# A change to a kernel

A Trainium2 kernel in Tile. Each change is traced through the code before it is run; then its result is given, and at the end why.

## The inputs

From the reference program:

~~~python
D_MODEL = 1024
BATCH = 1
SEQ = 256
DEPTH = 2
N_EVEN = (DEPTH + 1) // 2
N_ODD = DEPTH // 2
N_SUB = 3
D_FF = 2816
EPS = 1e-6
POOL_WINDOWS = (2, 4, 8, 16)
POOL_GROUPS = len(POOL_WINDOWS)
POOL_WIDTH = D_MODEL // 2
POOL_GROUP_DIM = POOL_WIDTH // POOL_GROUPS
DIFF_HEADS = 4
DIFF_HEAD_DIM = 64
DIFF_V_DIM = 2 * DIFF_HEAD_DIM
DIFF_QK_WIDTH = DIFF_HEADS * 2 * DIFF_HEAD_DIM
DIFF_WIDTH = DIFF_HEADS * DIFF_V_DIM
Q_BLOCK = 128
EVEN_IN = POOL_WIDTH + 2 * DIFF_QK_WIDTH + DIFF_WIDTH
EVEN_MIX = POOL_WIDTH + DIFF_WIDTH
MLSTM_HEADS = 4
MLSTM_QK_DIM = 128
MLSTM_V_DIM = 256
MLSTM_CHUNK = 128
MLSTM_QK_WIDTH = MLSTM_HEADS * MLSTM_QK_DIM
MLSTM_V_WIDTH = MLSTM_HEADS * MLSTM_V_DIM
ODD_IN = 2 * MLSTM_QK_WIDTH + 2 * MLSTM_V_WIDTH + 2 * MLSTM_HEADS
ODD_MIX = MLSTM_V_WIDTH
kernel_name = "hybrid_pool_diffattn_mlstm_macaron_adaln"
~~~

The reference program's inputs, by name, type and shape:

~~~text
x: float32 [1, 256, 1024]
c: float32 [1, 1024]
w_mod: float32 [2, 1024, 9216]
b_mod: float32 [2, 9216]
norm_g: float32 [2, 3, 1024]
w_ffn_gate: float32 [2, 2, 1024, 2816]
w_ffn_up: float32 [2, 2, 1024, 2816]
w_ffn_down: float32 [2, 2, 2816, 1024]
w_in_even: float32 [1, 1024, 2048]
w_pool: float32 [1, 4, 128, 128]
pool_scale: float32 [1, 512]
diff_lambda: float32 [1, 4, 64]
diff_subln_g: float32 [1, 128]
w_out_even: float32 [1, 1024, 1024]
w_in_odd: float32 [1, 1024, 3080]
b_gates_odd: float32 [1, 2, 4]
mlstm_norm_g: float32 [1, 1024]
w_out_odd: float32 [1, 1024, 1024]
final_g: float32 [1024]
~~~

## The kernel

This version passes the check below.

~~~python
from contextlib import ExitStack
import concourse.bass as bass
import concourse.tile as tile
from concourse import mybir
from concourse.masks import make_identity
from concourse._compat import with_exitstack
F32 = mybir.dt.float32
F32R = mybir.dt.float32r
AF = mybir.ActivationFunctionType
ALU = mybir.AluOpType
AX = mybir.AxisListType
P = 128
D = 1024
T = 256
KT = D // P
FF = 2816
NF = FF // P
DEPTH = 2
NSUB = 3
EPS = 1e-6
NEG = -1.0e30
CHUNK_UNITS = 16
HALF_UNITS = 8
WINDOWS = (2, 4, 8, 16)
LAMBDA_INIT = 0.2
NH = 4
XC = T + 2
def _blocks(text):
    return [(v[0], int(v[1])) for v in text.split()]
EVEN_IN_ORDER = _blocks("q0 k0 v0 q1 k1 v1 q2 k2 v2 q3 k3 v3 u3 u2 u1 u0")
EVEN_OFF = {"u": 0, "q": 4, "k": 8, "v": 12}
EVEN_OUT_K = (4, 5, 6, 3, 2, 7, 1, 0)
ODD_IN_ORDER = _blocks("k0 q0 v0 v1 k1 q1 v2 v3 k2 q2 v4 v5 k3 q3 v6 v7 o0 o1 o2 o3 o4 o5 o6 o7")
ODD_OFF = {"q": 0, "k": 4, "v": 8, "o": 16}
NSTART = 8
NEARLY = 5
CONST_BASE = 16512
RAW_PHASE, HIGH_PHASE, LOW_PHASE = 128, 448, 192
SKIP = 192
START_BLOCKS = [(f, i) for f in range(NSTART) for i in range(2)]
PACK, PACK2 = {}, {}
def _lay(d, items):
    o = 0
    for n, w in items:
        d[n] = (o, o + w)
        o += w
    return o
NPACK = _lay(PACK, (("norm_g", 48), ("final_g", 8), ("b_mod", 144), ("pool_scale", 4), ("subln_g", 1),
                    ("mlstm_g", 8), ("b_gates", 1)))
NPACK2 = _lay(PACK2, (("w_gates", 64), ("w_pool", 512), ("lam", 256)))
def sweep(blocks, ks, group=2, late=1):
    blocks, ks = list(blocks), list(ks)
    for b in blocks[:group]:
        for k in ks[:-late]:
            yield b, k
    for k in ks[-late:]:
        for b in blocks[:group]:
            yield b, k
    for b in blocks[group:]:
        for k in ks:
            yield b, k
def ffn_blocks():
    return [(f, i) for f in range(NF) for i in range(2)]
def ffn_sweep(first):
    if not first:
        yield from sweep(ffn_blocks(), range(KT))
        return
    for k in range(KT):
        for b in START_BLOCKS:
            yield b, k
    for b in ffn_blocks()[len(START_BLOCKS):]:
        for k in range(KT):
            yield b, k
def weight_units():
    units = []
    for l in range(DEPTH):
        for s in range(2):
            units += [((("gate", "up")[i], l, s), k, f) for (f, i), k in ffn_sweep(l == 0 and s == 0)]
            units += [(("down", l, s), f, n) for n, f in sweep(range(KT), range(NF))]
            if s == 1:
                continue
            if l % 2 == 0:
                units += [(("in_even", l // 2), k, EVEN_OFF[a] + i) for (a, i), k in sweep(EVEN_IN_ORDER, range(KT))]
                units += [(("out_even", l // 2), k, n) for n, k in sweep(range(KT), EVEN_OUT_K, 3, 2)]
            else:
                units += [(("in_odd", l // 2), k, ODD_OFF[a] + i) for (a, i), k in sweep(ODD_IN_ORDER, range(KT))]
                units += [(("out_odd", l // 2), k, n) for n, k in sweep(range(KT), range(KT), 4, 2)]
    return units
def mod_order():
    out = []
    for g in range(0, DEPTH * NSUB * 3, 3):
        norm = [(g + w) * KT + k for k in range(KT) for w in range(2)]
        out += norm
        if g:
            out[-2 * KT:-2 * KT] = [(g - 1) * KT + k for k in range(KT)]
    return out + [(DEPTH * NSUB * 3 - 1) * KT + k for k in range(KT)]
MOD_POINTS = ((8, 8), (41, 32), (72, 44), (104, 56), (124, 68), (145, 72))
def mod_schedule(nchunks):
    out = []
    for j in range(nchunks):
        v = 8.0 if j <= MOD_POINTS[0][0] else 72.0
        for (a, va), (b, vb) in zip(MOD_POINTS, MOD_POINTS[1:]):
            if a < j <= b:
                v = va + (vb - va) * (j - a) / (b - a)
        out.append(int(v + 1e-9))
    return out
@with_exitstack
def trunk_kernel(ctx: ExitStack, tc: tile.TileContext, xT, crow, pack, pack2, wst, mst, outT):
    nc = tc.nc
    nchunks = wst.shape[0]
    const = ctx.enter_context(tc.tile_pool(name="const", bufs=1))
    raw_pool = ctx.enter_context(tc.tile_pool(name="raw", bufs=5))
    wh_pool = ctx.enter_context(tc.tile_pool(name="wh", bufs=4))
    wl_pool = ctx.enter_context(tc.tile_pool(name="wl", bufs=4))
    tmp = ctx.enter_context(tc.tile_pool(name="tmp", bufs=2))
    small = ctx.enter_context(tc.tile_pool(name="small", bufs=2))
    skip = ctx.enter_context(tc.tile_pool(name="skip", bufs=1))
    hids = [ctx.enter_context(tc.tile_pool(name="hid0", bufs=23))]
    skip2 = ctx.enter_context(tc.tile_pool(name="skip2", bufs=1))
    hids.append(ctx.enter_context(tc.tile_pool(name="hid1", bufs=23)))
    ps_one = ctx.enter_context(tc.tile_pool(name="ps_one", bufs=8, space=bass.MemoryType.PSUM))
    uid = [0]
    def nm(s):
        uid[0] += 1
        return f"{s}_{uid[0]}"
    def one():
        return ps_one.tile([P, 512], F32, tag="one", name=nm("one"))
    turn = [0]
    def slot(dt=F32, i=None):
        if i is None:
            i = turn[0] = 1 - turn[0]
        return hids[i].tile([P, T], dt, tag="hid", name=nm("hid"))
    def slots():
        return slot(F32R, 0), slot(F32R, 1)
    def scol(n, w=1, bufs=None):
        kw = {} if bufs is None else {"bufs": bufs}
        return small.tile([P, w], F32, tag=n, name=nm(n), **kw)
    at = [CONST_BASE]
    def fixed(name, w, dt=F32, shape=None):
        at[0] += -(-w * 4 // 32) * 32
        return const.tile(shape or [P, w], dt, name=name)
    def fill(pool, w, name):
        if w:
            pool.tile([P, w // 4], F32, name=name)
    def up_to(phase, mod):
        w = (phase - at[0]) % mod
        at[0] += w
        fill(const, w, nm("fill"))
    modc, xh, xl = [], [], []
    for i in range(2 * KT):
        if i % 2 == 0:
            up_to(RAW_PHASE, 256)
        if i == KT:
            up_to(RAW_PHASE + 256, 512)
        (xh if i < KT else xl).append(fixed(f"x{i}", XC, F32R))
        if i % 2 == 1 and len(modc) < DEPTH * NSUB * 3:
            modc += [fixed(f"mod{len(modc) + j}", KT) for j in range(6)]
    mhalf = fixed("mhalf", 2)
    wgh = fixed("wgh", 64, F32R)
    up_to(HIGH_PHASE, 512)
    xs = [[fixed(f"xs{k}", T, F32R)] for k in range(KT)]
    wgl = fixed("wgl", 64, F32R)
    up_to(LOW_PHASE, 512)
    for k in range(KT):
        xs[k].append(fixed(f"xs{k}l", T, F32R))
    pk = fixed("pk", NPACK)
    pk2 = fixed("pk2", NPACK2)
    cact = fixed("cact", D)
    xa = fixed("xa", KT * T, shape=[P, KT, T])
    x = [xa[:, k, :] for k in range(KT)]
    rext = fixed("rext", XC)
    ident = fixed("ident", P)
    ones = fixed("ones", P)
    gc, hg = fixed("gc", 1), fixed("hg", KT)
    ghalf = fixed("ghalf", DEPTH * NSUB * 3 * KT)
    mask2 = fixed("mask2", P, F32R)
    identr = fixed("identr", P, F32R)
    maskT = fixed("maskT", P)
    tri = fixed("tri", P)
    band = fixed("band", len(WINDOWS) * 3 * P, shape=[P, len(WINDOWS), 3 * P])
    up_to(0, 512)
    fill(skip, SKIP, "skip")
    fill(skip2, (LOW_PHASE - HIGH_PHASE) % 512, "skip2")
    def pcol(n, i=0, w=1):
        if n in PACK:
            return pk[:, PACK[n][0] + i:PACK[n][0] + i + w]
        return pk2[:, PACK2[n][0] + i:PACK2[n][0] + i + w]
    cr = raw_pool.tile([P, 2048], F32, tag="raw", name="cr")[0:1, 0:D]
    nc.scalar.dma_start(cr, crow)
    nc.scalar.dma_start(pk, pack)
    for k in range(0, KT, 4):
        nc.sync.dma_start(xa[:, k:k + 4, :], xT[:, k:k + 4, :])
    nc.vector.memset(ones, 1.0)
    onesr = xs[KT - 1][1]
    nc.vector.tensor_copy(onesr, ones[:, 0:1].broadcast_to([P, T]))
    junk = scol("junk", 1)
    nc.scalar.activation(junk, ones[:, 0:1], AF.Silu)
    warm = one()
    def warm_up(n):
        for _ in range(n):
            tc.keep_in_program_order(nc.tensor.matmul(warm[:, 0:T], lhsT=onesr[:, 0:P], rhs=onesr, start=True,
                                                         stop=True))
    for i in range(2):
        ps = one()
        nc.tensor.matmul(ps, lhsT=ones[0:1, :], rhs=cr[:, i * 512:(i + 1) * 512], start=True, stop=True)
        nc.scalar.activation(cact[:, i * 512:(i + 1) * 512], ps, AF.Silu)
    nc.vector.memset(mhalf, -0.5)
    nc.vector.memset(rext[:, T:XC], 1.0)
    make_identity(nc, ident)
    def constants():
        m3 = tmp.tile([P, 2, 3 * P], F32, tag="sc", name="m3")[:, 0, 0:P]
        g = nc.gpsimd
        def band_mask(w, lo, n, b):
            m = band[:, b, lo:lo + n]
            yield lambda: g.affine_select(out=m, in_=m, pattern=[[1, n]], compare_op=ALU.is_ge, fill=0.0,
                                          base=0, channel_multiplier=-1)
            yield lambda: g.affine_select(out=m, in_=m, pattern=[[-1, n]], compare_op=ALU.is_ge, fill=0.0,
                                          base=w - 1, channel_multiplier=1)
            yield lambda: g.tensor_tensor(out=m[:, 0:P], in0=m[:, 0:P], in1=ident, op=ALU.subtract)
        yield lambda: g.memset(m3, 0.0)
        yield lambda: g.affine_select(out=m3, in_=m3, pattern=[[-1, P]], compare_op=ALU.is_ge, fill=NEG, base=0,
                                      channel_multiplier=1)
        yield lambda: g.tensor_copy(mask2, m3)
        yield lambda: g.tensor_copy(identr, ident)
        yield lambda: g.memset(maskT, 0.0)
        yield lambda: g.affine_select(out=maskT, in_=maskT, pattern=[[1, P]], compare_op=ALU.is_ge,
                                      fill=NEG, base=0, channel_multiplier=-1)
        yield lambda: g.memset(tri, 1.0)
        yield lambda: g.affine_select(out=tri, in_=tri, pattern=[[1, P]], compare_op=ALU.is_ge,
                                      fill=0.0, base=0, channel_multiplier=-1)
        for b, w in enumerate(WINDOWS):
            yield lambda: g.memset(band[:, b, :], 1.0 / w)
            for t in range(w - 1):
                yield lambda: g.memset(band[:, b, t:t + 1], 1.0 / (t + 1))
            for lo, n in ((0, T), (T, P)):
                yield from band_mask(w, lo, n, b)
    def constants_lane(behind):
        for i, piece in enumerate(constants()):
            with tc.issue_after(behind):
                piece()
            if i % 2:
                yield 4
        nc.sync.dma_start(pk2, pack2)
        yield 64
        nc.gpsimd.tensor_copy(wgh, pcol("w_gates", 0, 64))
        nc.gpsimd.tensor_tensor(out=wgl, in0=pcol("w_gates", 0, 64), in1=wgh.bitcast(F32), op=ALU.subtract)
    mod_sched = mod_schedule(nchunks)
    mods = mod_order()
    mod_done = [0]
    mod_wait = []
    def mod_chunk(parts=1):
        m = mod_done[0]
        mod_done[0] += 1
        r = raw_pool.tile([P, 2048], F32, tag="raw", name=nm("rawm"))
        w = 2048 // parts
        for i in range(parts):
            nc.sync.dma_start(r[:, i * w:(i + 1) * w], mst[m][:, i * w:(i + 1) * w])
        mod_wait.append((m, r))
    def mod_column(n):
        g = n // KT
        if g % 3 == 2 and (g // 3) % NSUB != 1:
            return 0.5, ghalf[:, n:n + 1]
        return 1.0, pcol("b_mod", n)
    def mod_sums(keep, sums=None):
        while len(mod_wait) > keep:
            m, r = mod_wait[0]
            if sums is None:
                mod_wait.pop(0)
            for i in range(2) if sums is None else range(sums):
                n = mods[2 * m + i]
                if n in mod_ready:
                    continue
                ri = r[:, i * D:(i + 1) * D]
                factor, first = mod_column(n)
                nc.vector.tensor_tensor_reduce(
                    out=ri, in0=ri, in1=cact, scale=factor, scalar=first,
                    op0=ALU.mult, op1=ALU.add, accum_out=modc[n // KT][:, n % KT:n % KT + 1])
                mod_ready[n] = True
            if sums is not None:
                return
    mod_ready = {}
    def mod_step(fresh):
        if mod_wait and mods[2 * mod_wait[0][0]] in mod_ready:
            mod_sums(len(mod_wait) - 1)
        elif mod_wait and fresh:
            mod_sums(0, 1)
    whs, wls, raws = {}, {}, {}
    loaded, split_done, unit_next = [0], [0], [0]
    look = [2]
    def load_half(i):
        c, sl = i // 2, slice((i % 2) * 1024, (i % 2 + 1) * 1024)
        if i % 2 == 0:
            raws[c] = raw_pool.tile([P, 2048], F32, tag="raw", name=nm("raww"))
            loaded[0] = c + 1
        nc.sync.dma_start(raws[c][:, sl], wst[c][:, sl])
    def high(i):
        whs[i] = wh_pool.tile([P, 1024], F32R, tag="wh", name=nm("wh"))
        nc.scalar.activation(whs[i], raws[i // 2][:, (i % 2) * 1024:(i % 2 + 1) * 1024], AF.Copy)
    def split_to(h):
        while split_done[0] <= min(h, 2 * nchunks - 1):
            i = split_done[0]
            split_done[0] += 1
            c = i // 2
            if loaded[0] <= c:
                while mod_done[0] < mod_sched[c]:
                    mod_chunk()
                raws[c] = raw_pool.tile([P, 2048], F32, tag="raw", name=nm("raww"))
                nc.sync.dma_start(raws[c], wst[c])
                loaded[0] = c + 1
            src = raws[c][:, (i % 2) * 1024:(i % 2 + 1) * 1024]
            if i not in whs:
                high(i)
            wls[i] = wl_pool.tile([P, 1024], F32R, tag="wl", name=nm("wl"))
            ins = nc.vector.tensor_tensor(out=wls[i], in0=src, in1=whs[i].bitcast(F32), op=ALU.subtract)
            with tc.issue_after(ins.ins):
                mod_step(i % 2 == 1)
    lanes = []
    def step(lane):
        try:
            lane[1] = unit_next[0] + next(lane[0])
        except StopIteration:
            lanes.remove(lane)
    def spawn(gen):
        lanes.append([gen, unit_next[0]])
        step(lanes[-1])
    def tick():
        for lane in list(lanes):
            if lane in lanes and lane[1] <= unit_next[0]:
                step(lane)
    def run_until(cond):
        while not cond():
            assert lanes
            for lane in list(lanes):
                if lane in lanes:
                    step(lane)
    def unit():
        u = unit_next[0]
        h = u // HALF_UNITS
        split_to(h + look[0])
        tick()
        unit_next[0] += 1
        sl = slice((u % HALF_UNITS) * P, (u % HALF_UNITS + 1) * P)
        return whs[h][:, sl], wls[h][:, sl]
    def mm3(out, r, start, stop, skip=False):
        wh, wl = unit()
        rh, rl = r
        nc.tensor.matmul(out, lhsT=wh, rhs=rh, start=start, stop=False, skip_group_check=skip)
        nc.tensor.matmul(out, lhsT=wl, rhs=rh, start=False, stop=False, skip_group_check=skip)
        nc.tensor.matmul(out, lhsT=wh, rhs=rl, start=False, stop=stop, skip_group_check=skip)
    def gemm(order, ks, rhs, out, done, early=()):
        ks = list(ks)
        for b, k in order:
            r = (xh[k], xl[k]) if b in early else rhs(k)
            mm3(out(b), r, k == ks[0], k == ks[-1])
            if k == ks[-1]:
                done(b)
    def need_mod(g, k0=0, k1=KT):
        while not all(g * KT + k in mod_ready for k in range(k0, k1)):
            mod_sums(len(mod_wait) - 1)
    A_cols = {}
    def mod_cols(l, s, k):
        if (l, s) not in A_cols:
            A_cols[(l, s)] = scol("acol", KT)
        g = (l * NSUB + s) * 3
        for w in range(2):
            need_mod(g + w, k, k + 1)
        a = A_cols[(l, s)][:, k:k + 1]
        nc.vector.scalar_tensor_tensor(out=a, in0=modc[g + 1][:, k:k + 1], scalar=1.0,
                                       in1=pcol("norm_g", (l * NSUB + s) * KT + k), op0=ALU.add, op1=ALU.mult)
        return a, modc[g][:, k:k + 1]
    stat = {}
    def square(k, eng, alone=False):
        if k == 0:
            stat["acc"], stat["sq"] = tmp.tile([P, XC], F32, tag="acc", name=nm("acc"))[:, 0:T], None
            nc.scalar.activation(stat["acc"], x[k], AF.Square)
            return
        sq = tmp.tile([P, T], F32, tag="sq", name=nm("sq"))
        nc.scalar.activation(sq, x[k], AF.Square)
        if alone:
            stat["sq"] = sq
        else:
            eng.tensor_tensor(out=stat["acc"], in0=stat["acc"], in1=sq, op=ALU.add)
    def prep_x(k, key):
        ak, bk = mod_cols(*key, k)
        bk = bk.broadcast_to([P, 2])
        nc.scalar.activation(xh[k][:, 0:T], x[k], AF.Copy, scale=ak)
        nc.vector.scalar_tensor_tensor(out=xl[k][:, 0:T], in0=x[k], scalar=ak, in1=xh[k][:, 0:T].bitcast(F32),
                                       op0=ALU.mult, op1=ALU.subtract)
        nc.vector.tensor_copy(xh[k][:, T:XC], bk)
        nc.vector.tensor_tensor(out=xl[k][:, T:XC], in0=bk, in1=xh[k][:, T:XC].bitcast(F32), op=ALU.subtract)
    def rstd_cols(ss, n, width, tag):
        v = scol(tag + "v", width)
        nc.vector.tensor_scalar(out=v, in0=ss, scalar1=1.0 / n, scalar2=EPS, op0=ALU.mult, op1=ALU.add)
        r = scol(tag + "r", width)
        nc.gpsimd.tensor_tensor(out=r, in0=v, in1=mhalf[:, 0:width], op=ALU.pow)
        return r
    def stats_sum():
        ps = one()
        for i in range(2):
            sl = slice(i * P, (i + 1) * P)
            parts = [v for v in (stat["acc"], stat["sq"]) if v is not None]
            for j, v in enumerate(parts):
                nc.tensor.matmul(ps[:, i:i + 1], lhsT=v[:, sl], rhs=ones[:, 0:1], start=j == 0,
                                 stop=j == len(parts) - 1)
        r = rstd_cols(ps[:, 0:2], D, 2, "n")
        stat["rcol"] = r
    def stats_bcast():
        ps = one()
        for i in range(2):
            nc.tensor.matmul(ps[:, i * P:(i + 1) * P], lhsT=stat["rcol"][:, i:i + 1].broadcast_to([P, P]), rhs=ident,
                             start=True, stop=True)
        return ps[:, 0:T]
    ready = {"stats": False, "wait": [], "x": -1}
    def stats_lane(wait, key, then=None):
        yield wait
        stats_sum()
        yield 7
        ps = stats_bcast()
        nc.scalar.activation(rext[:, 0:T], ps, AF.Copy)
        ready["stats"] = True
        for f in ready["wait"]:
            f()
        ready["wait"] = []
        if then is not None:
            then()
        shift = modc[(key[0] * NSUB + key[1]) * 3]
        for k in range(KT):
            yield 4
            norm_x(k, rext[:, 0:T], A_cols[key][:, k:k + 1], shift[:, k:k + 1], xs[k])
            ready["x"] = k
    def norm_x(k, r, a, b, to):
        xn = tmp.tile([P, T], F32, tag="sq", name=nm("xn"))
        nc.vector.scalar_tensor_tensor(out=xn, in0=x[k], scalar=a, in1=r, op0=ALU.mult, op1=ALU.mult)
        nc.scalar.activation(to[0], xn, AF.Identity, bias=b)
        nc.vector.scalar_tensor_tensor(out=to[1], in0=xn, scalar=b, in1=to[0].bitcast(F32),
                                       op0=ALU.add, op1=ALU.subtract)
    def normed(k):
        run_until(lambda: ready["x"] >= k)
        return xs[k]
    def after_stats(f):
        if ready["stats"]:
            f()
        else:
            ready["wait"].append(f)
    def residual(l, s, n, ps, nxt):
        nc.vector.scalar_tensor_tensor(out=x[n], in0=ps, scalar=modc[(l * NSUB + s) * 3 + 2][:, n:n + 1], in1=x[n],
                                       op0=ALU.mult, op1=ALU.add)
        if nxt is not None:
            prep_x(n, nxt)
            square(n, nc.gpsimd)
        else:
            square(n, nc.gpsimd, n == KT - 1)
            nc.scalar.activation(fin[:, n, :], x[n], AF.Copy, scale=pcol("final_g", n))
    def to_x(l, s, order, ks, rhs, nxt):
        outs = {}
        def out(n):
            if n not in outs:
                outs[n] = one()
            return outs[n][:, 0:T]
        def done(n):
            if n == 0:
                need_mod((l * NSUB + s) * 3 + 2)
            residual(l, s, n, outs.pop(n)[:, 0:T], nxt)
        gemm(order, ks, rhs, out, done)
    def swiglu(f, hs, gate, bias_g, up, bias_u):
        sg = tmp.tile([P, T], F32, tag="sg", name=nm("sg"))
        nc.scalar.activation(sg, gate, AF.Silu, bias=bias_g)
        h = tmp.tile([P, XC], F32, tag="h", name=nm("h"))[:, 0:T]
        nc.vector.scalar_tensor_tensor(out=h, in0=up, scalar=bias_u, in1=sg, op0=ALU.add, op1=ALU.mult)
        hh, hl = slots()
        nc.scalar.activation(hh[:, 0:T], h, AF.Copy)
        nc.gpsimd.tensor_tensor(out=hl[:, 0:T], in0=h, in1=hh[:, 0:T].bitcast(F32), op=ALU.subtract)
        hs[f] = (hh[:, 0:T], hl[:, 0:T])
    def ffn(l, s, nxt):
        hs, ts = {}, {}
        early = [b for b in ffn_blocks() if b[0] < NEARLY]
        def done(b):
            f, i = b
            if i == 0:
                return
            if b not in early:
                g, u = (ts.pop((f, i))[:, 0:T] for i in range(2))
                swiglu(f, hs, g, 0.0, u, 0.0)
                return
            def evac():
                t = tmp.tile([P, 2, XC], F32, tag="t", name=nm("t"))
                for i in range(2):
                    nc.vector.tensor_tensor(out=t[:, i, :], in0=ts.pop((f, i))[:, 0:XC], in1=rext, op=ALU.mult)
                swiglu(f, hs, t[:, 0, 0:T], t[:, 0, T:T + 1], t[:, 1, 0:T], t[:, 1, T:T + 1])
            after_stats(evac)
        def out(b):
            if b not in ts:
                ts[b] = one()
            return ts[b][:, 0:XC] if b in early else ts[b][:, 0:T]
        ready["stats"], ready["x"] = False, -1
        spawn(stats_lane(15, (l, s)))
        gemm(ffn_sweep(False), range(KT), normed, out, done, early)
        to_x(l, s, sweep(range(KT), range(NF)), range(NF), lambda f: hs[f], nxt)
    def first_ffn(nxt):
        hs, ts, xn = {}, {}, []
        mod_chunk(2)
        for i in range(2):
            load_half(i)
        acc, sq = [slot()[:, 0:T] for _ in range(2)], [slot()[:, 0:T] for _ in range(KT)]
        for k in range(KT):
            to = acc[0] if k == 0 else acc[1] if k == 4 else sq[k]
            if k in (2, 3, 5, 6, 7):
                nc.scalar.activation(to, x[k], AF.Square)
            else:
                nc.vector.tensor_tensor(out=to, in0=x[k], in1=x[k], op=ALU.mult)
            if k % 4:
                last = nc.vector.tensor_tensor(out=acc[k // 4], in0=acc[k // 4], in1=to, op=ALU.add)
                tc.keep_in_program_order(last)
        warm_up(8)
        pss = one()
        for j, v in enumerate(acc):
            for i in range(2):
                tc.keep_in_program_order(
                    nc.tensor.matmul(pss[:, i:i + 1], lhsT=v[:, i * P:(i + 1) * P], rhs=ones[:, 0:1],
                                     start=j == 0 and i == 0, stop=j == 1, skip_group_check=True))
            warm_up((2, 7)[j])
        v = scol("nv", 2)
        with tc.issue_after(last.ins):
            mod_sums(0, 1)
        nv = nc.vector.tensor_scalar(out=v, in0=pss[:, 0:2], scalar1=1.0 / D, scalar2=EPS, op0=ALU.mult, op1=ALU.add)
        tc.keep_in_program_order(nv)
        stat["rcol"] = scol("nr", 2)
        pw = nc.gpsimd.tensor_tensor(out=stat["rcol"], in0=v, in1=mhalf, op=ALU.pow)
        after = nc.vector.tensor_copy(scol("after", 2), stat["rcol"])
        tc.keep_in_program_order(after)
        with tc.issue_after(after.ins):
            mod_sums(0)
        psb = stats_bcast()
        warm_up(4)
        def bank(f):
            if f not in ts:
                ts[f] = one()
            return ts[f]
        def out(b):
            f, i = b
            return bank(f)[:, i * T:(i + 1) * T]
        def done(b):
            f, i = b
            if i == 1:
                t = ts.pop(f)
                swiglu(f, hs, t[:, 0:T], 0.0, t[:, T:2 * T], 0.0)
        order = list(ffn_sweep(True))
        nb = len(START_BLOCKS)
        nh = 2
        look[0] = 0
        for k in range(KT):
            if k:
                mod_chunk()
                mod_sums(0)
            while nh * HALF_UNITS < (k + 1) * nb:
                load_half(nh)
                nh += 1
            a, b = mod_cols(0, 0, k)
            xn.append(slot()[:, 0:T])
            if k == 0:
                for i in range(2):
                    high(i)
            xi = nc.vector.scalar_tensor_tensor(out=xn[k], in0=x[k], scalar=a, in1=psb if k == 0 else rext[:, 0:T],
                                                op0=ALU.mult, op1=ALU.mult)
            xc = nc.scalar.activation(xs[k][0], xn[k], AF.Identity, bias=b)
            if k == 0:
                tc.keep_in_program_order(xc)
                tc.keep_in_program_order(nc.scalar.activation(rext[:, 0:T], psb, AF.Copy))
                with tc.issue_after(xi.ins):
                    split_to(1)
            nc.vector.scalar_tensor_tensor(out=xs[k][1], in0=xn[k], scalar=b, in1=xs[k][0].bitcast(F32),
                                           op0=ALU.add, op1=ALU.subtract)
            split_to(((k + 1) * nb - 1) // HALF_UNITS)
            if k == 0:
                ws = [(out(b), unit(), b) for b, _ in order[0:nb]]
                for j in range(3):
                    for o, (wh, wl), b in ws:
                        tc.keep_in_program_order(
                            nc.tensor.matmul(o, lhsT=wl if j == 1 else wh, rhs=xs[0][j // 2],
                                             start=j == 0 and b[1] == 0, stop=False, skip_group_check=True))
                spawn(constants_lane(pw.ins))
                continue
            for b, _ in order[k * nb:(k + 1) * nb]:
                mm3(out(b), xs[k], False, k == KT - 1, True)
                if k == KT - 1:
                    done(b)
        look[0] = 2
        with tc.issue_after(xi.ins):
            nc.vector.tensor_scalar(out=ghalf, in0=pcol("b_mod", 0, 144), scalar1=0.5, scalar2=None, op0=ALU.mult)
            nc.vector.tensor_scalar(out=gc, in0=pcol("subln_g"), scalar1=1.0 - LAMBDA_INIT, scalar2=None, op0=ALU.mult)
            nc.vector.tensor_scalar(out=hg, in0=pcol("mlstm_g", 0, 8), scalar1=0.5, scalar2=None, op0=ALU.mult)
        gemm(order[KT * nb:], range(KT), lambda k: xs[k], out, done)
        to_x(0, 0, sweep(range(KT), range(NF)), range(NF), lambda f: hs[f], nxt)
    def split_y(src, col):
        yh, yl = slots()
        nc.scalar.activation(yh[:, 0:T], src, AF.Copy, scale=col)
        nc.vector.scalar_tensor_tensor(out=yl[:, 0:T], in0=src, scalar=col, in1=yh[:, 0:T].bitcast(F32),
                                       op0=ALU.mult, op1=ALU.subtract)
        return yh[:, 0:T], yl[:, 0:T]
    def in_proj(key, blocks, then, done):
        outs = {}
        early = blocks[:2 * NEARLY]
        def out(b):
            if b not in outs:
                outs[b] = one()
            return outs[b][:, 0:XC] if b in early else outs[b][:, 0:T]
        def evac(b):
            t = tmp.tile([P, XC], F32, tag="h", name=nm("ti"))
            nc.vector.tensor_tensor(out=t, in0=outs.pop(b)[:, 0:XC], in1=rext, op=ALU.mult)
            done(b, t[:, 0:T], t[:, T:T + 1])
        def landed(b):
            if b in early:
                after_stats(lambda: evac(b))
            else:
                done(b, outs.pop(b)[:, 0:T], 0.0)
        ready["stats"], ready["x"] = False, -1
        spawn(stats_lane(15, key, then))
        gemm(sweep(blocks, range(KT)), range(KT), normed, out, landed, early)
    def keep(src, bias):
        p = slot()
        nc.scalar.activation(p[:, 0:T], src, AF.Identity, bias=bias)
        return p
    def even_mixer(l, nxt):
        lamc = scol("lamc", 4)
        parts, vT, ys = {}, {}, {}
        def scalars():
            for i in range(2):
                la = pcol("lam", 128 * i, 64)
                nc.vector.tensor_tensor_reduce(
                    out=la, in0=la, in1=pcol("lam", 128 * i + 64, 64), scale=1.0, scalar=0.0,
                    op0=ALU.mult, op1=ALU.add, accum_out=lamc[:, i:i + 1])
            nc.scalar.activation(lamc[:, 0:2], lamc[:, 0:2], AF.Exp)
            nc.vector.tensor_tensor(out=lamc[:, 2:3], in0=lamc[:, 1:2], in1=lamc[:, 0:1], op=ALU.subtract)
            nc.vector.tensor_scalar(out=lamc[:, 3:4], in0=lamc[:, 2:3], scalar1=LAMBDA_INIT, scalar2=None,
                                    op0=ALU.subtract)
        def head(h):
            yield 8
            q, kk = parts.pop(("q", h)), parts.pop(("k", h))
            pp = [one(), one()]
            for c in range(2):
                rows = slice(64 * c, 64 * c + 64)
                nc.tensor.matmul(pp[c][:, 0:4 * P].rearrange("p (a b) -> p a b", b=2 * P)[:, :, 0:P], lhsT=identr,
                                 rhs=mask2.rearrange("p (a b) -> p a b", a=1).broadcast_to([P, 2, P]), start=True,
                                 stop=False, skip_group_check=True)
                nc.tensor.matmul(pp[c][:, 0:P], lhsT=q[rows, 0:P], rhs=kk[rows, 0:P], start=False, stop=True,
                                 skip_group_check=True)
                nc.tensor.matmul(pp[c][:, P:3 * P], lhsT=q[rows, P:T], rhs=kk[rows, 0:T], start=False, stop=True,
                                 skip_group_check=True)
            sc = tmp.tile([P, 2, 3 * P], F32, tag="sc", name=nm("sc"))
            cols = (slice(0, P), slice(P, 3 * P))
            mx, nb, sm, r = (small.tile([P, 2, 2], F32, tag=n, name=nm(n)) for n in ("mx", "nb", "sm", "rs"))
            for i in range(2):
                for c in range(2):
                    nc.vector.tensor_reduce(out=mx[:, i, c:c + 1], in_=pp[c][:, cols[i]], axis=AX.X, op=ALU.max)
            nc.vector.tensor_scalar(out=nb, in0=mx, scalar1=-0.125, scalar2=None, op0=ALU.mult)
            for i in range(2):
                for c in range(2):
                    nc.scalar.activation(sc[:, c, cols[i]], pp[c][:, cols[i]], AF.Exp, bias=nb[:, i, c:c + 1],
                                         scale=0.125, accum_out=sm[:, i, c:c + 1])
            nc.vector.reciprocal(r, sm)
            r1 = scol("r1", 2)
            nc.vector.tensor_scalar(out=r1, in0=r[:, :, 1], scalar1=lamc[:, 3:4], scalar2=None, op0=ALU.mult)
            for i in range(2):
                nc.scalar.activation(sc[:, 0, cols[i]], sc[:, 0, cols[i]], AF.Copy, scale=r[:, i, 0:1])
                nc.vector.scalar_tensor_tensor(out=sc[:, 0, cols[i]], in0=sc[:, 1, cols[i]], scalar=r1[:, i:i + 1],
                                               in1=sc[:, 0, cols[i]], op0=ALU.mult, op1=ALU.add)
            yield 28
            pt = one()
            for j in range(3):
                nc.tensor.transpose(out=pt[:, j * P:(j + 1) * P], in_=sc[:, 0, j * P:(j + 1) * P], identity=ident)
            aT = tmp.tile([P, 3 * P], F32, tag="aT", name=nm("aT"), bufs=3)
            nc.scalar.activation(aT, pt[:, 0:3 * P], AF.Copy)
            yield 12
            while h not in vT:
                yield 1
            po = one()
            nc.tensor.matmul(po[:, 0:P], lhsT=aT[:, 0:P], rhs=vT[h][:, 0:P], start=True, stop=True)
            nc.tensor.matmul(po[:, P:T], lhsT=aT[:, P:2 * P], rhs=vT[h][:, 0:P], start=True, stop=False)
            nc.tensor.matmul(po[:, P:T], lhsT=aT[:, 2 * P:3 * P], rhs=vT[h][:, P:T], start=False, stop=True)
            ss = scol("ss", 2)
            oq = slot()
            for i in range(2):
                sl = slice(i * P, (i + 1) * P)
                nc.scalar.activation(oq[:, sl], po[:, sl], AF.Square, accum_out=ss[:, i:i + 1])
            rr = rstd_cols(ss, P, 2, "h")
            for i in range(2):
                sl = slice(i * P, (i + 1) * P)
                nc.scalar.activation(oq[:, sl], po[:, sl], AF.Copy, scale=rr[:, i:i + 1])
            yield 12
            py = one()
            for i in range(2):
                sl = slice(i * P, (i + 1) * P)
                nc.tensor.transpose(out=py[:, sl], in_=oq[:, sl], identity=ident)
            ys[4 + h] = split_y(py[:, 0:T], gc)
        def turn_v(i):
            yield 12
            p = parts.pop(("v", i))
            pt = one()
            for j in range(2):
                nc.tensor.transpose(out=pt[:, j * P:(j + 1) * P], in_=p[:, j * P:(j + 1) * P], identity=ident)
            v = slot()
            nc.scalar.activation(v[:, 0:T], pt[:, 0:T], AF.Copy)
            yield 9
            vT[i] = v
        def pool_group(g, src, bias):
            u = keep(src, bias)
            yield 16
            pz = one()
            for i in range(2):
                sl = slice(i * P, (i + 1) * P)
                nc.tensor.matmul(pz[:, sl], lhsT=u[:, sl], rhs=pcol("w_pool", g * P, P), start=True, stop=True)
            z = slot()
            nc.scalar.activation(z[:, 0:T], pz[:, 0:T], AF.Copy)
            yield 18
            ps = one()
            nc.tensor.matmul(ps[:, 0:P], lhsT=z[:, 0:P], rhs=band[:, g, 0:P], start=True, stop=True)
            nc.tensor.matmul(ps[:, P:T], lhsT=z[:, 0:P], rhs=band[:, g, P:T], start=True, stop=False)
            nc.tensor.matmul(ps[:, P:T], lhsT=z[:, P:T], rhs=band[:, g, T:3 * P], start=False, stop=True)
            ys[g] = split_y(ps[:, 0:T], pcol("pool_scale", g))
        def done(blk, src, bias):
            kind, i = blk
            if kind == "u":
                spawn(pool_group(i, src, bias))
                return
            parts[blk] = keep(src, bias)
            if kind == "v":
                spawn(turn_v(i))
            if kind == "k":
                spawn(head(i))
        def rhs(k):
            run_until(lambda: k in ys)
            return ys[k]
        in_proj((l, 1), EVEN_IN_ORDER, scalars, done)
        to_x(l, 1, sweep(range(KT), EVEN_OUT_K, 3, 2), EVEN_OUT_K, rhs, nxt)
    def odd_mixer(l, nxt):
        st = {"ready": False, "dw": {}, "qw": {}}
        QS = 128.0 ** -0.5
        parts, ST, kTw, qp, hnT, ys = {}, {}, {}, {}, {}, {}
        def new(n):
            return small.tile([P, 2, 4], F32, tag=n, name=nm(n))
        def gates():
            yield 1
            pg = one()
            for k in range(KT):
                sl = slice(8 * k, 8 * k + 8)
                nc.tensor.matmul(pg[0:8, 0:XC], lhsT=wgh[:, sl], rhs=xh[k], start=k == 0, stop=False)
                nc.tensor.matmul(pg[0:8, 0:XC], lhsT=wgh[:, sl], rhs=xl[k], start=False, stop=False)
                nc.tensor.matmul(pg[0:8, 0:XC], lhsT=wgl[:, sl], rhs=xh[k], start=False, stop=k == KT - 1)
            gr = tmp.tile([P, XC], F32, tag="acc", name=nm("gr"))
            gb = small.tile([8, 1], F32, tag="gb", name=nm("gb"))
            nc.vector.tensor_tensor(out=gr[0:8, :], in0=pg[0:8, 0:XC], in1=rext[0:8, :], op=ALU.mult)
            nc.vector.tensor_tensor(out=gb, in0=gr[0:8, T:T + 1], in1=pcol("b_gates")[0:8, :], op=ALU.add)
            nc.scalar.activation(gr[0:8, 0:T], gr[0:8, 0:T], AF.Identity, bias=gb)
            yield 5
            pgt = one()
            for c in range(2):
                nc.tensor.transpose(out=pgt[:, 8 * c:8 * c + 8], in_=gr[0:8, c * P:(c + 1) * P],
                                    identity=ident[0:8, 0:8])
            g = small.tile([P, 2, 8], F32, tag="gt", name=nm("gt"))
            nc.vector.tensor_copy(g.rearrange("p a b -> p (a b)"), pgt[:, 0:16])
            f = g[:, :, 4:8]
            ab, e, u, d, ln, lf = (new(n) for n in ("ab", "e", "u", "d", "ln", "lf"))
            nc.scalar.activation(ab, f, AF.Abs)
            nc.scalar.activation(e, ab, AF.Exp, scale=-1.0)
            nc.vector.tensor_scalar(out=u, in0=e, scalar1=1.0, scalar2=None, op0=ALU.add)
            nc.scalar.activation(ln, u, AF.Ln)
            nc.vector.scalar_tensor_tensor(out=d, in0=u, scalar=-1.0, in1=e, op0=ALU.add, op1=ALU.subtract)
            nc.vector.reciprocal(u, u)
            nc.vector.tensor_tensor(out=d, in0=d, in1=u, op=ALU.mult)
            nc.vector.tensor_tensor(out=ln, in0=ln, in1=d, op=ALU.subtract)
            nc.vector.scalar_tensor_tensor(out=lf, in0=f, scalar=0.0, in1=ln, op0=ALU.min, op1=ALU.subtract)
            yield 24
            pc = one()
            nc.tensor.matmul(pc[:, 0:8], lhsT=tri, rhs=lf.rearrange("p a b -> p (a b)"), start=True, stop=True)
            b, col = new("bb"), new("col")
            nc.vector.tensor_copy(b.rearrange("p a b -> p (a b)"), pc[:, 0:8])
            nc.vector.tensor_tensor(out=col, in0=g[:, :, 0:4], in1=b, op=ALU.subtract)
            yield 5
            pr = one()
            for c in range(2):
                nc.tensor.transpose(out=pr[0:4, c * P:(c + 1) * P], in_=col[:, c, :], identity=ident)
                nc.tensor.transpose(out=pr[0:4, T + c * P:T + (c + 1) * P], in_=b[:, c, :], identity=ident)
            rw = tmp.tile([P, 2, XC], F32, tag="t", name=nm("rw")).rearrange("p a b -> p (a b)")[0:4, 0:512]
            nc.vector.tensor_copy(rw, pr[0:4, :])
            mr = small.tile([4, T], F32, tag="mr", name=nm("mr"), bufs=1)
            mp = small.tile([4, 1], F32, tag="mp", name=nm("mp"))
            zr = small.tile([4, P], F32, tag="zr", name=nm("zr"), bufs=1)
            nc.vector.memset(zr, NEG)
            nc.vector.tensor_tensor_scan(out=mr[:, 0:P], data0=rw[:, 0:P], data1=zr, initial=0.0,
                                         op0=ALU.max, op1=ALU.max)
            nc.vector.tensor_tensor(out=mp, in0=rw[:, T + P - 1:T + P], in1=mr[:, P - 1:P], op=ALU.add)
            nc.vector.tensor_tensor_scan(out=mr[:, P:T], data0=rw[:, P:T], data1=zr, initial=mp,
                                         op0=ALU.max, op1=ALU.max)
            dg = small.tile([4, 2, 4], F32, tag="dg4", name=nm("dg4"))
            nc.vector.tensor_scalar(out=dg[:, 0, :], in0=ident[0:4, 0:4], scalar1=mp, scalar2=None, op0=ALU.mult)
            nc.vector.tensor_scalar(out=dg[:, 1, :], in0=ident[0:4, 0:4], scalar1=mr[:, P - 1:P], scalar2=None,
                                    op0=ALU.mult)
            yield 14
            pm = one()
            nc.tensor.matmul(pm[:, 0:8], lhsT=ones[0:4, :], rhs=dg.rearrange("p a b -> p (a b)"),
                             start=True, stop=True)
            for c in range(2):
                nc.tensor.transpose(out=pm[:, 8 + 4 * c:12 + 4 * c], in_=mr[:, c * P:(c + 1) * P],
                                    identity=ident[0:4, 0:4])
            mc = small.tile([P, 4, 4], F32, tag="mc", name=nm("mc"))
            nc.vector.tensor_copy(mc.rearrange("p a b -> p (a b)"), pm[:, 0:16])
            thr, wc = new("thr"), scol("wc", 4)
            nc.vector.tensor_tensor(out=thr, in0=b, in1=mc[:, 2:4, :], op=ALU.add)
            nc.scalar.activation(thr, thr, AF.Exp, scale=-1.0)
            nc.vector.tensor_tensor(out=wc, in0=col[:, 0, :], in1=mc[:, 1, :], op=ALU.subtract)
            nc.scalar.activation(wc, wc, AF.Exp)
            nc.vector.tensor_scalar(out=wc, in0=wc, scalar1=QS, scalar2=None, op0=ALU.mult)
            for h in range(NH):
                pb4 = one()
                nc.tensor.matmul(pb4[:, 0:T], lhsT=ident[0:4, h:h + 1].broadcast_to([4, P]), rhs=mr,
                                 start=True, stop=True)
                dw, qw = slot(), slot()
                for c in range(2):
                    sl = slice(c * P, (c + 1) * P)
                    nc.vector.tensor_tensor(out=dw[:, sl], in0=maskT, in1=pb4[:, sl], op=ALU.subtract)
                    nc.scalar.activation(dw[:, sl], dw[:, sl], AF.Exp, bias=col[:, c, h:h + 1])
                nc.scalar.activation(qw[:, 0:P], pb4[:, P:T], AF.Exp, bias=mc[:, 0, h:h + 1], scale=-1.0)
                st["dw"][h], st["qw"][h] = dw, qw
                yield 6
            st["thr"], st["wc"], st["ready"] = thr, wc, True
        def head_qk(h):
            yield 10
            while not st["ready"]:
                yield 1
            yield 4 * h
            q, kk = parts.pop(("q", h)), parts.pop(("k", h))
            pq = one()
            ps, pt = pq[:, 0:T], pq[:, T:2 * T]
            for c in range(2):
                sl = slice(c * P, (c + 1) * P)
                nc.tensor.matmul(ps[:, sl], lhsT=kk[:, sl], rhs=q[:, sl], start=True, stop=True)
            s = slot()
            nc.vector.scalar_tensor_tensor(out=s[:, 0:T], in0=ps[:, 0:T], scalar=QS, in1=st["dw"].pop(h)[:, 0:T],
                                           op0=ALU.mult, op1=ALU.mult)
            nc.tensor.transpose(out=pt[:, 0:P], in_=kk[:, 0:P], identity=ident)
            kw, qw = slot(), slot()
            nc.scalar.activation(kw[:, 0:P], pt[:, 0:P], AF.Copy, scale=st["wc"][:, h:h + 1])
            nc.vector.tensor_tensor(out=qw[:, 0:P], in0=q[:, P:T], in1=st["qw"].pop(h)[:, 0:P], op=ALU.mult)
            yield 6
            ST[h], kTw[h], qp[h] = s, kw, qw
        def head_v(h):
            yield 9
            va = tmp.tile([P, 2, XC], F32, tag="t", name=nm("va"))
            pt = one().rearrange("p (a b) -> p a b", a=2)
            for c in range(2):
                for j in range(2):
                    nc.tensor.transpose(out=pt[:, c, j * P:(j + 1) * P],
                                        in_=parts[("v", 2 * h + j)][:, c * P:(c + 1) * P], identity=ident)
            nc.scalar.activation(va[:, :, 0:T], pt[:, :, 0:T], AF.Copy)
            nc.vector.memset(va[:, :, T:T + 1], 1.0)
            yield 6
            while h not in ST:
                yield 1
            NV = T + 1
            pc = one()
            nc.tensor.matmul(pc[:, 0:NV], lhsT=kTw[h][:, 0:P], rhs=va[:, 0, 0:NV], start=True, stop=True)
            cp = tmp.tile([P, XC], F32, tag="acc", name=nm("cp"))
            nc.scalar.activation(cp[:, 0:NV], pc[:, 0:NV], AF.Copy)
            yield 8
            num = [one(), one()]
            nc.tensor.matmul(num[0][:, 0:NV], lhsT=ST[h][:, 0:P], rhs=va[:, 0, 0:NV], start=True, stop=True)
            nc.tensor.matmul(num[1][:, 0:NV], lhsT=ST[h][:, P:T], rhs=va[:, 1, 0:NV], start=True, stop=False)
            nc.tensor.matmul(num[1][:, 0:NV], lhsT=qp[h][:, 0:P], rhs=cp[:, 0:NV], start=False, stop=True)
            r, ss = scol("dr", 2), scol("dss", 2)
            hq = [slot(), slot()]
            for c in range(2):
                nc.scalar.activation(r[:, c:c + 1], num[c][:, T:NV], AF.Abs)
            nc.vector.tensor_tensor(out=r, in0=r, in1=st["thr"][:, :, h], op=ALU.max)
            nc.vector.reciprocal(r, r)
            for c in range(2):
                nc.scalar.activation(hq[c][:, 0:T], num[c][:, 0:T], AF.Square, scale=r[:, c:c + 1],
                                     accum_out=ss[:, c:c + 1])
            rr = rstd_cols(ss, T, 2, "h")
            nc.vector.tensor_tensor(out=rr, in0=rr, in1=r, op=ALU.mult)
            for c in range(2):
                nc.scalar.activation(hq[c][:, 0:T], num[c][:, 0:T], AF.Copy, scale=rr[:, c:c + 1])
            yield 26
            pt = one().rearrange("p (a b) -> p a b", a=2)
            for j in range(2):
                for c in range(2):
                    nc.tensor.transpose(out=pt[:, j, c * P:(c + 1) * P], in_=hq[c][:, j * P:(j + 1) * P],
                                        identity=ident)
            for j in range(2):
                hn = slot()
                nc.scalar.activation(hn[:, 0:T], pt[:, j, 0:T], AF.Copy, scale=hg[:, 2 * h + j:2 * h + j + 1])
                hnT[2 * h + j] = hn
        def done(blk, src, bias):
            kind, i = blk
            if kind == "o":
                th = slot()
                nc.scalar.activation(th[:, 0:T], src, AF.Tanh, scale=0.5)
                spawn(gate_h(i, th))
                return
            parts[blk] = keep(src, bias)
            if kind == "q":
                spawn(head_qk(i))
            if kind == "v" and i % 2 == 1:
                spawn(head_v(i // 2))
        def gate_h(i, th):
            while i not in hnT:
                yield 1
            y = slot()[:, 0:T]
            nc.vector.scalar_tensor_tensor(out=y, in0=th[:, 0:T], scalar=1.0, in1=hnT[i][:, 0:T],
                                           op0=ALU.add, op1=ALU.mult)
            yh, yl = slots()
            nc.scalar.activation(yh[:, 0:T], y, AF.Copy)
            nc.vector.tensor_tensor(out=yl[:, 0:T], in0=y, in1=yh[:, 0:T].bitcast(F32), op=ALU.subtract)
            ys[i] = (yh[:, 0:T], yl[:, 0:T])
        def rhs(k):
            run_until(lambda: k in ys)
            return ys[k]
        in_proj((l, 1), ODD_IN_ORDER, lambda: spawn(gates()), done)
        to_x(l, 1, sweep(range(KT), range(KT), 4, 2), range(KT), rhs, nxt)
    fin = None
    for l in range(DEPTH):
        if l == 0:
            first_ffn((l, 1))
        else:
            ffn(l, 0, (l, 1))
        if l % 2 == 0:
            even_mixer(l, (l, 2))
        else:
            odd_mixer(l, (l, 2))
        last = l + 1 == DEPTH
        if last:
            fin = raw_pool.tile([P, KT, T], F32, tag="raw", name="fin")
        ffn(l, 2, None if last else (l + 1, 0))
    warm = one()
    def warm_end(n):
        for _ in range(n):
            tc.keep_in_program_order(nc.tensor.matmul(warm[:, 0:T], lhsT=xs[0][0][:, 0:P], rhs=xs[1][0], start=True,
                                                      stop=True))
    pss = one()
    for j, v in enumerate((stat["acc"], stat["sq"])):
        for i in range(2):
            tc.keep_in_program_order(
                nc.tensor.matmul(pss[:, i:i + 1], lhsT=v[:, i * P:(i + 1) * P], rhs=ones[:, 0:1],
                                 start=j == 0 and i == 0, stop=j == 1, skip_group_check=True))
        warm_end((6, 9)[j])
    stat["rcol"] = rstd_cols(pss[:, 0:2], D, 2, "n")
    ps = stats_bcast().rearrange("p (a t) -> p a t", a=1)
    nc.scalar.activation(rext[:, 0:T], ps[:, 0, :], AF.Copy)
    rb = rext[:, 0:T].rearrange("p (a t) -> p a t", a=1)
    for eng, src, k, w in ((nc.vector, ps, 0, 1), (nc.gpsimd, rb, 6, 2), (nc.vector, ps, 1, 2), (nc.vector, ps, 3, 2),
                           (nc.vector, ps, 5, 1)):
        eng.tensor_tensor(out=fin[:, k:k + w, :], in0=src.broadcast_to([P, w, T]), in1=fin[:, k:k + w, :], op=ALU.mult)
        nc.sync.dma_start(outT[:, k:k + w, :], fin[:, k:k + w, :])
def kernel(**inputs):
    import numpy as np
    import concourse.bacc as _bacc
    import concourse.tile as _tile
    from concourse.bass_utils import run_bass_kernel_spmd as _run
    a = {k: np.asarray(v) for k, v in inputs.items()}
    mats = {}
    for l in range(DEPTH):
        for s in range(2):
            mats[("gate", l, s)] = a["w_ffn_gate"][l, s]
            mats[("up", l, s)] = a["w_ffn_up"][l, s]
            mats[("down", l, s)] = a["w_ffn_down"][l, s]
    mats[("in_even", 0)] = a["w_in_even"][0]
    mats[("out_even", 0)] = a["w_out_even"][0]
    mats[("in_odd", 0)] = a["w_in_odd"][0]
    mats[("out_odd", 0)] = a["w_out_odd"][0]
    units = weight_units()
    nchunks = -(-len(units) // CHUNK_UNITS)
    wst = np.zeros((nchunks, P, CHUNK_UNITS, P), np.float32)
    for u, (m, r, c) in enumerate(units):
        wst[u // CHUNK_UNITS, :, u % CHUNK_UNITS, :] = mats[m][r * P:(r + 1) * P, c * P:(c + 1) * P]
    wst = wst.reshape(nchunks, P, CHUNK_UNITS * P)
    wm = a["w_mod"].transpose(0, 2, 1).reshape(DEPTH * 9 * KT, P, D)[mod_order()]
    mst = np.ascontiguousarray(wm.reshape(-1, 2, P, D).transpose(0, 2, 1, 3)).reshape(-1, P, 2 * D)
    def cols(v):
        return np.ascontiguousarray(v.reshape(-1, P).T)
    pack, pack2 = np.zeros((P, NPACK), np.float32), np.zeros((P, NPACK2), np.float32)
    def put(n, v):
        to, at = (pack, PACK[n]) if n in PACK else (pack2, PACK2[n])
        to[:, at[0]:at[1]] = v
    put("norm_g", cols(a["norm_g"]))
    put("final_g", cols(a["final_g"]))
    put("b_mod", cols(a["b_mod"]))
    put("pool_scale", cols(a["pool_scale"]))
    put("subln_g", cols(a["diff_subln_g"]))
    put("mlstm_g", cols(a["mlstm_norm_g"]))
    pack[:8, PACK["b_gates"][0]] = a["b_gates_odd"].reshape(8)
    put("w_gates", a["w_in_odd"][0][:, 3072:3080].reshape(KT, P, 8).transpose(1, 0, 2).reshape(P, 64))
    put("w_pool", a["w_pool"][0].transpose(1, 0, 2).reshape(P, 512))
    put("lam", np.broadcast_to(a["diff_lambda"].reshape(1, 256), (P, 256)))
    arrays = {
        "xT": np.ascontiguousarray(a["x"][0].T.reshape(KT, P, T).transpose(1, 0, 2)),
        "crow": np.ascontiguousarray(a["c"].reshape(1, D)),
        "pack": pack, "pack2": pack2, "wst": wst, "mst": mst,
    }
    nc = _bacc.Bacc("TRN2", target_bir_lowering=False, num_devices=1)
    args = [nc.dram_tensor(n, v.shape, F32, kind="ExternalInput").ap() for n, v in arrays.items()]
    args.append(nc.dram_tensor("outT", (P, KT, T), F32, kind="ExternalOutput").ap())
    with _tile.TileContext(nc) as tc:
        trunk_kernel(tc, *args)
    r = _run(nc, [arrays], core_ids=[0])
    o = np.asarray(r.results[0]["outT"])
    return np.ascontiguousarray(o.transpose(1, 0, 2).reshape(D, T).T).reshape(1, T, D)
~~~

## The check

Each version is built for the chip and then run in the instruction-level simulator with its race detector on. The run must end, and the outputs must be finite and agree with the reference within bounds. A version can fail by a data race, a semaphore race, a deadlock, NaN or inf, wrong values, a read of memory that it has not written, or a refusal by the build. The simulator fills memory that was never written with NaN and refuses most reads of bytes that still belong to an earlier tile. Tile gives a tile its slot at its first write; tiles of one tag take their slots in the order in which the code first writes them, while other ready work may be reordered; a deadlock over slots is found when the kernel is built.

## Change 1, to the kernel above

~~~diff
--- before.py
+++ after.py
@@ -94,7 +94,7 @@
         if g:
             out[-2 * KT:-2 * KT] = [(g - 1) * KT + k for k in range(KT)]
     return out + [(DEPTH * NSUB * 3 - 1) * KT + k for k in range(KT)]
-MOD_POINTS = ((8, 8), (41, 32), (72, 44), (104, 56), (124, 68), (145, 72))
+MOD_POINTS = ((8, 8), (41, 32), (72, 45), (111, 63), (124, 68), (145, 72))
 def mod_schedule(nchunks):
     out = []
     for j in range(nchunks):
@@ -234,16 +234,19 @@
                 yield lambda: g.memset(band[:, b, t:t + 1], 1.0 / (t + 1))
             for lo, n in ((0, T), (T, P)):
                 yield from band_mask(w, lo, n, b)
-    def constants_lane(behind):
-        for i, piece in enumerate(constants()):
-            with tc.issue_after(behind):
-                piece()
-            if i % 2:
-                yield 4
-        nc.sync.dma_start(pk2, pack2)
-        yield 64
-        nc.gpsimd.tensor_copy(wgh, pcol("w_gates", 0, 64))
-        nc.gpsimd.tensor_tensor(out=wgl, in0=pcol("w_gates", 0, 64), in1=wgh.bitcast(F32), op=ALU.subtract)
+    pieces = []
+    def some_constants(behind, n=5):
+        if not pieces:
+            nc.sync.dma_start(pk2, pack2)
+            pieces.extend(constants())
+            pieces.append(lambda: nc.gpsimd.tensor_copy(wgh, pcol("w_gates", 0, 64)))
+            pieces.append(lambda: nc.gpsimd.tensor_tensor(out=wgl, in0=pcol("w_gates", 0, 64), in1=wgh.bitcast(F32),
+                                                          op=ALU.subtract))
+            pieces.append(None)
+        with tc.issue_after(behind):
+            for _ in range(n):
+                if pieces[0] is not None:
+                    pieces.pop(0)()
     mod_sched = mod_schedule(nchunks)
     mods = mod_order()
     mod_done = [0]
@@ -469,8 +472,9 @@
         nc.vector.scalar_tensor_tensor(out=h, in0=up, scalar=bias_u, in1=sg, op0=ALU.add, op1=ALU.mult)
         hh, hl = slots()
         nc.scalar.activation(hh[:, 0:T], h, AF.Copy)
-        nc.gpsimd.tensor_tensor(out=hl[:, 0:T], in0=h, in1=hh[:, 0:T].bitcast(F32), op=ALU.subtract)
+        low = nc.gpsimd.tensor_tensor(out=hl[:, 0:T], in0=h, in1=hh[:, 0:T].bitcast(F32), op=ALU.subtract)
         hs[f] = (hh[:, 0:T], hl[:, 0:T])
+        return low
     def ffn(l, s, nxt):
         hs, ts = {}, {}
         early = [b for b in ffn_blocks() if b[0] < NEARLY]
@@ -543,7 +547,9 @@
             f, i = b
             if i == 1:
                 t = ts.pop(f)
-                swiglu(f, hs, t[:, 0:T], 0.0, t[:, T:2 * T], 0.0)
+                low = swiglu(f, hs, t[:, 0:T], 0.0, t[:, T:2 * T], 0.0)
+                if f >= NSTART:
+                    some_constants(low.ins)
         order = list(ffn_sweep(True))
         nb = len(START_BLOCKS)
         nh = 2
@@ -578,7 +584,6 @@
                         tc.keep_in_program_order(
                             nc.tensor.matmul(o, lhsT=wl if j == 1 else wh, rhs=xs[0][j // 2],
                                              start=j == 0 and b[1] == 0, stop=False, skip_group_check=True))
-                spawn(constants_lane(pw.ins))
                 continue
             for b, _ in order[k * nb:(k + 1) * nb]:
                 mm3(out(b), xs[k], False, k == KT - 1, True)
~~~

### Trace

**Step 1. The hunks.**
1. `MOD_POINTS`: two middle points move. This touches the prefetch of modulation chunks, tag `raw` (5 buffers).
2. `constants_lane` becomes the list `pieces` plus `some_constants`. This touches `m3` (tag `sc`), `mask2`, `identr`, `maskT`, `tri`, `band`, `pk2`, `wgh`, `wgl`.
3. `swiglu` keeps its last GpSimd instruction in `low` and returns it.
4. In `first_ffn`, `done` calls `some_constants(low.ins)` for `f >= NSTART`.
5. `spawn(constants_lane(pw.ins))` is removed.

**Step 2. The schedule of modulation chunks.** Is any chunk now asked for later than before, or more than one per weight chunk?
- At j=72 the value is 45, where it was 44.
- At j=104 it is 45 + 18·32/39 = 59.8, where it was 56.
- At j=111 it is 63, where it was 56 + 12·7/20 = 60.2.
- At j=124 and j=145 it is 68 and 72, as before.

No chunk is later, so `need_mod` never meets an emptier queue because of this hunk. The slopes are 13/31 = 0.42, 18/39 = 0.46 and 5/13 = 0.38. Each is under one per weight chunk, so `while mod_done[0] < mod_sched[c]: mod_chunk()` adds at most one there. Each weight chunk has two halves, and `mod_step` takes one sum on an odd half and the rest on the next half. The `mod_wait` queue therefore drains as fast as it fills, and five `raw` buffers cover the current weight chunks plus one modulation chunk. The total stays at 72 chunks (144 columns, two each).

**Step 3. Does the list run out in time?** `constants()` yields eight pieces first (memset m3, select, mask2, identr, memset maskT, select, memset tri, select). Each window then yields one memset, w−1 column memsets and two `band_mask` runs of three pieces. For w = 2, 4, 8, 16 that is 8, 10, 14 and 22, so 54. With the eight this makes 62, and the two `wgh`/`wgl` lambdas make 64 before the `None`. Calls come at f = 8..21, which is 14 calls of five, so 70 ≥ 64. The `None` is never popped, so `pieces[0]` always exists and `if not pieces` is true only once. The count holds.

**Step 4. Operands and order of the new calls.** `low` is a GpSimd `tensor_tensor` on SBUF operands, and its `.ins` is used as `pw.ins` was. Every piece is a GpSimd memset, select, copy or `tensor_tensor` on SBUF, so no PSUM operand appears. `issue_after(behind)` adds an edge on that same engine to an instruction already traced, and the pieces hold no slot that this instruction waits for, so it makes no cycle. The removed lane carried no semaphore wait of its own; its `yield 64` only counted units. `pk2` is loaded by `nc.sync.dma_start(pk2, pack2)` in the first call, before the traced reads of `w_gates`, and the tracked read after write orders them. `lam` and `w_pool` are read only in `even_mixer`, which is traced later. `m3` is the only `sc` tile until the even heads.

**Step 5. When do the lambdas evaluate their variables?** The old lane used `for i, piece in enumerate(constants())` and called `piece()` while the generator stood at that yield. The new line is `pieces.extend(constants())`, which runs the generator to its end before any lambda is called. A Python lambda reads the enclosing variable when it is called.

In the generator frame, `yield lambda: g.memset(band[:, b, :], 1.0 / w)` and `yield lambda: g.memset(band[:, b, t:t + 1], 1.0 / (t + 1))` take `b`, `w` and `t` from the loop. After exhaustion these are b = 3, w = 16, t = 14.

Are the mask lambdas affected as well? `yield from band_mask(w, lo, n, b)` passes its arguments while the generator runs, and each call has its own frame with its own `m = band[:, b, lo:lo + n]`, `w` and `n`. Those still point at the intended window. The first eight pieces use single-assigned names and are right.

**Step 6. The pieces run by hand.**
- First window (b = 0, w = 2): piece 9 writes `band[:, 3, :]` with 1/16, and piece 10 writes `band[:, 3, 14:15]` with 1/15. Piece 11 is the select with `in_=band[:, 0, 0:256]`. No instruction has written those bytes.
- Middle window (b = 2, w = 8): its memset and seven column memsets again hit plane 3, and its select reads `band[:, 2, 0:256]`, also unwritten.
- Last window (b = 3): plane 3 is written, but columns 0..13 hold 1/16 in place of 1/(t+1), and only column 14 holds 1/15.

Does anything else fill planes 0..2? The tile comes from `band = fixed("band", ...)` in the `const` pool with one buffer. The only writers are these memsets and the in-place selects and subtracts. The bytes belong to no earlier tile, so they hold the simulator's NaN fill.

**Step 7. Where it leads.** The first offending instruction is the select of piece 11, issued at f = 9 (pieces 6 to 10 run at f = 9 when counted from f = 8 as 1 to 5, so piece 11 opens the call at f = 10). By that count the read is in the third call. The select keeps its input where the condition holds, so NaN stays in the kept region. The following `tensor_tensor` subtracts `ident` from it. Later `pool_group` uses `rhs=band[:, g, 0:P]` for g = 0..2, and NaN would spread through `ys[g]` into the residual. Plane 3 alone would give wrong values in the first tokens.

**Step 8. Remaining places.** `mask2` and `identr` come from pieces 3 and 4, run in the first call, well before the even heads. `wgh` and `wgl` are pieces 63 and 64, run in the thirteenth call (f = 20), and outside these pieces are first read in `gates` of the odd mixer. Both close.

**Step 9. Weighing.** The certain fault, on every schedule, is the late binding of `b`, `w` and `t`: planes 0, 1 and 2 of `band` are read without ever being written. That read comes before the NaN reaches an output and before the wrong plane 3 can matter. The forecast is a failure by a read of unwritten memory, with NaN as its closest alternative description.

Verdict before the run: it reads memory that it has not written, or goes out of bounds (chance of passing: 2 in 100).

### Result

The version read memory that it had not written, or went out of bounds.

~~~text
RuntimeError: Attempt to read data for sbuf tensor band_161 (id: 73) accessed memory that's uninitialized
~~~

## Trying a fix

Steps 5 and 6 found this fault: `band_161` (id 73) is the tile `band`, whose planes 0 to 2 stay unwritten. The message names no plane or instruction; by step 7 the first read is piece 11. The repair tried here binds `b`, `w` and `t` when each memset lambda is made.

~~~diff
--- before.py
+++ after.py
@@ -230,7 +230,7 @@
                                       fill=0.0, base=0, channel_multiplier=-1)
         for b, w in enumerate(WINDOWS):
-            yield lambda: g.memset(band[:, b, :], 1.0 / w)
+            yield lambda b=b, w=w: g.memset(band[:, b, :], 1.0 / w)
             for t in range(w - 1):
-                yield lambda: g.memset(band[:, b, t:t + 1], 1.0 / (t + 1))
+                yield lambda b=b, t=t: g.memset(band[:, b, t:t + 1], 1.0 / (t + 1))
             for lo, n in ((0, T), (T, P)):
                 yield from band_mask(w, lo, n, b)
~~~

Default arguments are evaluated at each `yield`, so every plane gets its own memset before its selects, and columns 0 to w-2 get 1/(t+1). The mask lambdas already have one frame per call. The list still has 64 pieces for 70 places, and no tile or byte is added. What remains is a fault that the early stop hid, such as a `raw` slot deadlock from the moved schedule; step 2 argues against it. Chance of passing: 93 in 100.

The patched version passed the check.

The run confirms that binding `b`, `w` and `t` in the two memset lambdas cures the fault; the patched version was not run on a chip. The patch adds no order and gives up nothing of the change. The try was wrong to name a `raw` slot deadlock as a fault that the early stop could hide: such a deadlock is found when the kernel is built, and the failing version had been built before the simulator stopped at the read. No run tested the moved `MOD_POINTS` alone. The code shows no other place to mend.

## Why change 1 failed

The rule is Python's: a lambda reads an enclosing variable when it is called, while a default argument is evaluated when the lambda is made. The same two lambdas stood in the first kernel, protected by `for i, piece in enumerate(constants())` with `piece()` called before the generator went on. By the code a chip would be harmed too: planes 0 to 2 would be built from leftover bytes (not run).

The trace in hindsight. The forecast was right. Step 5 decided it, by asking when the lambdas evaluate `b`, `w` and `t`. Step 7 is false where it says the select of piece 11 is "issued at f = 9": five pieces per call put 1 to 5 at f = 8, 6 to 10 at f = 9 and 11 at f = 10, as the same step then states. The recount of 62 + 2 = 64 pieces against 14 × 5 = 70 places holds. The failing run confirms the unwritten read of `band`. Its build had already found no slot deadlock with the moved points of step 2, but the simulator stopped before the rest of that schedule was run; the patched version keeps those points and passed. The wrong columns of plane 3, which step 6 also found, were never reached as a failure, and the same two defaults mend them.

To carry over. When a generator that yields lambdas over its loop variables is collected into a list before the lambdas are called, check what each name holds at call time, and whether arguments bound earlier, as in `band_mask`, still name bytes that some piece writes.
